# A change to a kernel

A Trainium2 kernel in raw Bass. Each change is traced through the code before it is run; then its result is given, and at the end why.

## The inputs

From the reference program:

~~~python
D_MODEL = 1024
BATCH = 1
SEQ = 256
DEPTH = 2
MLA_HEADS = 8
MLA_NOPE = 64
MLA_ROPE = 32
MLA_QK = MLA_NOPE + MLA_ROPE
MLA_V = 64
MLA_Q_RANK = 384
MLA_KV_RANK = 256
ROPE_BASE = 10000.0
Q_BLOCK = 128
GLA_HEADS = 4
GLA_DK = 64
GLA_DV = 128
GLA_GATE_RANK = 16
GLA_TAU = 16.0
GLA_CHUNK = 64
S5_CH = 512
S5_GROUP = 16
S5_GROUPS = S5_CH // S5_GROUP
S5_STATE = 64
S5_DT_MIN = 0.001
S5_DT_MAX = 0.1
N_BRANCH = 3
BRANCH_W = 512
D_FF = 4 * D_MODEL
EPS = 1e-6
IN_SIZES = (MLA_Q_RANK, MLA_KV_RANK, MLA_ROPE,
            GLA_HEADS * GLA_DK, GLA_HEADS * GLA_DK, GLA_HEADS * GLA_DV, GLA_GATE_RANK, GLA_HEADS * GLA_DV,
            S5_CH,
            N_BRANCH * D_MODEL)
D_IN = sum(IN_SIZES)
DEPTH_2 = 1
HEAD_DIM = 64
HEADS_PER_GROUP = 8
DILATED_GROUPS = ((128, 1), (512, 4), (2048, 16))
N_GROUPS = len(DILATED_GROUPS)
N_ATTN_HEADS = N_GROUPS * HEADS_PER_GROUP
ATTN_W = N_ATTN_HEADS * HEAD_DIM
ATTN_OUT_W = HEADS_PER_GROUP * HEAD_DIM
BLOCK = 128
RMS_EPS = 1e-6
def setup_inputs(seed=0):
    out = dict(first_inputs(seed))
    for name, value in second_inputs(seed + 1).items():
        if name != "x":
            out[name + "_2"] = value
    return out
def setup_inputs(seed=0):
    import zlib
    import numpy as np
    out = dict(_drawn_inputs(seed))
    spreads = {}
    factors = {'mla_q_norm_g': 8.0,
     'mla_kv_norm_g': 8.0,
     'mla_q_head_g': 8.0,
     'mla_k_head_g': 8.0,
     'gla_b_gate': 2.752,
     'gla_out_g': 5.876,
     's5_lam_re': 64.0,
     's5_b_re': 3.423,
     's5_b_im': 3.375,
     's5_c_re': 3.444,
     's5_c_im': 3.448,
     's5_b_glu': 48.772,
     'gate_b': 8.0,
     'rel_bias_table_2': 8.005,
     'b_glu_2': 18.075,
     'b_dw_2': 9.731,
     'b_conv_ln_2': 18.719,
     'b_conv_out_2': 12.407,
     'g_post_ffn_2': 8.524,
     'g_pre_mix_2': 6.216,
     'g_conv_ln_2': 6.663,
     'g_post_mix_2': 7.252}
    for name, (base, spread) in spreads.items():
        noise = np.random.default_rng([zlib.crc32(name.encode()), seed]).standard_normal(out[name].shape)
        drawn = base * np.exp(spread * noise) if base else spread * noise
        out[name] = __import__('jax').numpy.asarray(drawn.astype(out[name].dtype))
    for name, factor in factors.items():
        out[name] = (out[name] * factor).astype(out[name].dtype)
    return out
~~~

## The kernel

This version passes the check below. Parts that the changes do not touch are left out, as marked.

~~~python
import numpy as np
P = 128
T = 256
NT = T // P
DM = 1024
KD = DM // P
DEPTH = 2
HEADS, NOPE, ROPE, VD = 8, 64, 32, 64
QK = NOPE + ROPE
QR, KVR = 384, 256
GH, GDK, GDV, GRANK, CHUNK = 4, 64, 128, 16, 64
S5C, S5G, S5I, S5N = 512, 32, 16, 64
SJ = S5G * S5N // P
# ... lines 14 to 26 left out
Z_TILES = 19
# ... lines 28 to 32 left out
ROWS = {}
def _rows():
    at = 0
# ... lines 36 to 39 left out
        ROWS[name] = (at, n)
# ... lines 41 to 43 left out
def shape_constants():
    f = np.float32
    parts, where, at = [], {}, 0
# ... lines 47 to 109 left out
def build(nc, A, consts_dram, oneh_dram, where, out_dram, scratch):
# ... lines 111 to 118 left out
    NS = len(SLABS)
    I_Z, I_GV, I_GATE, I_UQ, I_GLU, I_UKV = 0, 19, 23, 39, 43, 45
    I_BRC, I_BRB, I_BRA, I_OUT, I_FF = 47, 55, 63, 67, 75
# ... lines 122 to 130 left out
    with ctx:
        def sb(name, shape, dt=f32, c=ctx):
            return c.enter_context(nc.sbuf_tensor(name, shape, dt))
        def sem(name):
            return ctx.enter_context(nc.semaphore(name))
# ... lines 136 to 140 left out
        sq = sb("sq", [P, KD, T])
# ... lines 142 to 151 left out
        rows = sb("rows", [P, P])
        cols = sb("cols", [P, P])
        def C(name, p0=0, p1=P):
            at, n = where[name]
            return cst[p0:p1, at:at + n]
        first = ExitStack()
        Z = sb("Z", [P, Z_TILES + 1, T], c=first)
        gv = sb("gv", [P, NT, BR], c=first)
        G = sb("G", [P, 3 * KD, T], c=first)
        AR = sb("AR", [P, 8192], c=first)
        WK = sb("WK", [P, 4608], c=first)
        o_hi = sb("o_hi", [P, 5, T], f32r, c=first)
        o_lo = sb("o_lo", [P, 5, T], f32r, c=first)
        dtr = sb("dtr", [SJ, 2 + P], c=first)
# ... lines 166 to 173 left out
        wg = Z[0:GRANK, Z_TILES, :]
# ... lines 175 to 177 left out
        Vt = AR[:, 4096:5120].rearrange("p (b n) -> p b n", b=NT)
# ... lines 179 to 197 left out
        ps = ctx.enter_context(nc.psum_tensor("ps", [P, 8 * 512], f32))
        def bank(i):
            return ps[:, 512 * i:512 * i + 512]
        def pair(i):
            return bank(i).rearrange("p (a t) -> p a t", a=2)
        PG = [bank(i) for i in range(PG_BANKS)]
        PY = bank(3)
        PA = [bank(4 + i) for i in range(4)]
# ... lines 206 to 209 left out
        used = sig("used", NS, 1)
# ... lines 211 to 215 left out
        vec_in = sig("vec_in", 16 * (len(ROWS) + 2))
# ... lines 217 to 221 left out
        sq_ok = sig("sq_ok", 2)
        ss_ok = sig("ss_ok", 2)
# ... lines 224 to 226 left out
        hl_ok = sig("hl_ok", 3)
# ... lines 228 to 244 left out
        pt_ok = sig("pt_ok", 8)
        pv_ps = sig("pv_ps", 4)
        gates_t = sig("gates_t", 2)
        oh_pair = sig("oh_pair", 4)
        ol_pair = sig("ol_pair", 4)
# ... lines 250 to 283 left out
        x_end = sig("x_end", 1, 1)
# ... lines 285 to 289 left out
        def col(name, i=0, p0=0, p1=P):
            at = ROWS[name][0] + i
# ... lines 292 to 297 left out
        L = DEPTH
        J_GLU, J_Q, J_K, J_V, J_GATE, J_AO, J_CO, J_MO, J_FF = 0, 16, 28, 40, 52, 68, 72, 80, 88
        V_GLU, V_Q, V_K, V_V, V_GATE, V_FF = 0, 8, 14, 20, 26, 34
        NC2 = FFN2 // 256
        second = ExitStack()
        q2 = sb("q2", [P, 12, T], c=second)
        k2 = sb("k2", [P, 12, T], c=second)
        v2 = sb("v2", [P, NT, ATTN_W], c=second)
# ... lines 306 to 309 left out
        o2_hi = sb("o2_hi", [P, 4, T], f32r, c=second)
        o2_lo = sb("o2_lo", [P, 4, T], f32r, c=second)
        Sb = [sb(f"Sb{i}", [P, 768], c=second) for i in range(2)]
        PT2 = [sb(f"PT2{i}", [P, 768], c=second) for i in range(2)]
# ... lines 314 to 317 left out
        oneh = PT2[0][0:99, 0:384]
        tabl = PT2[0][0:99, 384:408]
        brow = PT2[1][0:24, 0:384]
        wdw = q2[0:CONVW, 0:4, :].rearrange("p a t -> p (a t)")
# ... lines 322 to 324 left out
        tab_in = sig("tab_in", 0)
        vec2_in = sig("vec2_in", 0)
        brow_ps = sig("brow_ps", 0)
        brow_ok = sig("brow_ok", 0)
        brow_out = sig("brow_out", 0)
        bb_in = sig("bb_in", 0)
        cols2_ps = sig("cols2_ps", 0)
# ... lines 332 to 334 left out
        s2_rd = sig("s2_rd", 0)
# ... lines 336 to 339 left out
        pt2_ok = sig("pt2_ok", 0)
        pv2_ps = sig("pv2_ps", 0)
        o2h_ok = sig("o2h_ok", 0)
        o2l_ok = sig("o2l_ok", 0)
# ... lines 344 to 364 left out
        def col2(name, i=0):
            at = ROWS2[name][0] + i
            return cols[:, at:at + 1]
# ... lines 368 to 370 left out
        def up2_at(c):
            return J_FF if c == 0 else J_FF + 6 * c - 2
        def down2_at(c):
# ... lines 374 to 397 stand in the diff
                    band = bass.AP(scratch.tensor, 0, [[1, P], [384, 24], [1, 2 * P]])
                    sp.dma_start(BB[:, :, :], band).then_inc(bb_in.s, 16)
            sp.wait_ge(fin_ok.s, 1)
            sp.dma_start(out_dram[0].rearrange("(b p) n -> p b n", p=P), out_v).then_inc(stored.s, 16)
            sp.wait_ge(stored.s, 16)
        def pool_second(pool):
            for i in range(N2):
                _, _, kt, _, n = SL2[i]
                pool.wait_ge(hi_done.s, hi_done(L, i + 1))
                pool.wait_ge(used.s, used(L, max(i - RING + 1, 0)))
                nc.gpsimd.tensor_tensor(out=w_lo[i % RING][:, 0:kt * n], in0=raw[i % RING][:, 0:kt * n],
                                        in1=w_hi[i % RING][:, 0:kt * n], op=ALU.subtract).then_inc(lo_done.s, 1)
        def act_second(act):
# ... lines 411 to 417 left out
            def prep(upto):
                while ready[0] < min(upto, N2):
                    i = ready[0]
                    _, _, kt, _, n = SL2[i]
                    act.wait_ge(loaded[i % RING].s, loaded[i % RING](L, 16 * (i // RING + 1)))
                    act.wait_ge(used.s, used(L, max(i - RING + 1, 0)))
                    A_(w_hi[i % RING][:, 0:kt * n], raw[i % RING][:, 0:kt * n], ACT.Copy).then_inc(hi_done.s, 1)
                    ready[0] += 1
            def evacuate(u, last, writes):
                prep(last + RING)
                act.wait_ge(used.s, used(L, last + 1))
# ... lines 429 to 436 left out
            def pre_norm(k, slab):
                A_(sq[:, :, :], xT[:, :, :], ACT.Square).then_inc(sq_ok.s, 1)
                prep(slab)
                act.wait_ge(ss_ok.s, ss_ok(L, k))
                rms(PA[0][:, 0:T], DM, rs[:, 0:T]).then_inc(rs_ok.s, 1)
                act.wait_ge(hf_ok.s, hf_ok(L, 1 if k == 1 else 4))
                A_(h_hi[:, :, :], sq[:, :, :], ACT.Copy).then_inc(hh_ok.s, 1)
            def post_norm(k):
                A_(sq[:, :, :], PAall.rearrange("p (a t) -> p a t", t=T), ACT.Square).then_inc(post_sq.s, 1)
                act.wait_ge(post_ss.s, k)
                rms(PY[:, 0:T], DM, rs[:, 0:T]).then_inc(post_rs.s, 1)
            act.wait_ge(x_end.s, x_end(L, 0))
            pre_norm(1, 2)
            act.wait_ge(cols2_ok.s, 1)
            for j in range(KD):
                b = pair((V_GLU + j) % 3)
                if j >= 2:
                    act.wait_ge(glu_ok.s, j - 1)
                evacuate(V_GLU + j, J_GLU + 2 * j + 1, [
# ... lines 456 to 458 left out
            for r, (V0, J0, dst) in enumerate(((V_Q, J_Q, q2), (V_K, J_K, k2))):
                for u in range(6):
                    src = PG[(V0 + u) % 3].rearrange("p (n c) -> p n c", c=P)
                    d = dst[:, 2 * u:2 * u + 2, :].rearrange("p a t -> p (a t)").rearrange("p (n c) -> p n c", c=P)
                    evacuate(V0 + u, J0 + 2 * u + 1, [(d, src if r else reverse(src), ACT.Copy, {})])
            for u in range(6):
                evacuate(V_V + u, J_V + 2 * u + 1,
                         [(v2[:, :, 256 * u:256 * u + 256], pair((V_V + u) % 3), ACT.Copy, {})])
            def gate(u):
                evacuate(V_GATE + u, J_GATE + 2 * u + 1,
                         [(G2[:, 2 * u:2 * u + 2, :], pair((V_GATE + u) % 3), ACT.Tanh, dict(scale=0.5))])
            def exps(n):
                w = 3 * P * (n % 2 + 1)
# ... lines 472 to 490 stand in the diff
            act.wait_ge(xc_ok.s, 1)
            A_(sq[:, :, :], CA[:, :, :], ACT.Square).then_inc(lsq_ok.s, 1)
            act.wait_ge(ln_ps.s, 1)
            rms(PY[:, 0:T], DM, rs[:, 0:T], "eps_ln").then_inc(ln_rs.s, 1)
# ... lines 495 to 501 left out
            act.wait_ge(hf_ok.s, hf_ok(L, 2))
            A_(h_hi[:, :, :], CA[:, :, :], ACT.Copy, scale=0.5).then_inc(hh_ok.s, 1)
            prep(J_MO + 2)
            act.wait_ge(hf_ok.s, hf_ok(L, 3))
            A_(h_hi[:, :, :], G2[:, 0:KD, :], ACT.Copy, scale=0.5).then_inc(hh_ok.s, 1)
            prep(J_FF + 2)
            act.wait_ge(used.s, used(L, J_MO + KD))
            post_norm(1)
            act.wait_ge(post_ok.s, 1)
            pre_norm(2, J_FF + 2)
            for c in range(NC2):
# ... lines 513 to 516 left out
                if c == 0:
                    act.wait_ge(o2l_ok.s, 4)
# ... lines 519 to 522 left out
            act.wait_ge(used.s, used(L, N2))
            post_norm(2)
        def dve_second(dve):
# ... lines 526 to 531 left out
            def tt(out, a, b, op):
                return V.tensor_tensor(out=out, in0=a, in1=b, op=op)
            def stt(out, a, s, b, op0, op1):
                return V.scalar_tensor_tensor(out=out, in0=a, scalar=s, in1=b, op0=op0, op1=op1)
            def pre_norm(k, gain):
                dve.wait_ge(rs_ok.s, rs_ok(L, k))
                for j in range(KD):
                    ins = stt(sq[:, j, :], xT[:, j, :], col2(gain, j), rs[:, 0:T], ALU.mult, ALU.mult)
                ins.then_inc(hf_ok.s, 1)
                f = 1 if k == 1 else 4
                dve.wait_ge(hh_ok.s, hh_ok(L, f))
                tt(h_lo[:, :, :], sq[:, :, :], h_hi[:, :, :], ALU.subtract).then_inc(hl_ok.s, 1)
                dve.wait_ge(hl_ok.s, hl_ok(L, f))
            def post_norm(k, gain):
                dve.wait_ge(post_rs.s, k)
                for j in range(KD):
                    ins = stt(sq[:, j, :], PAall[:, T * j:T * j + T], col2(gain, j), rs[:, 0:T], ALU.mult, ALU.mult)
# ... lines 549 to 556 stand in the diff
            link(V.tensor_scalar(nb2[:, 0:8], cols[:, a:a + 8], 0.5, None, ALU.mult))
# ... lines 558 to 566 stand in the diff
                stt(Up[:, j, CONVW - 1:], fr[:, j % 2, 1, :], 1.0, fr[:, j % 2, 0, :], ALU.add, ALU.mult)\
                    .then_inc(glu_ok.s, 1)
            dve.wait_ge(glu_ok.s, KD)
            for j in range(KD):
# ... lines 571 to 576 left out
                ins = V.tensor_scalar(CA[:, j, :], CA[:, j, :], 0.5, col2("b_dw", j), ALU.mult, ALU.add)
            ins.then_inc(conv_ok.s, 1)
            def maxima(n):
                b = n % 2
# ... lines 581 to 587 stand in the diff
                dve.wait_ge(s2_rd.s, n + 1)
                link(V.tensor_reduce(st2[:, b:b + 1], Sb[b][:, 0:3 * w], AX.X, ALU.max))
                V.tensor_scalar(st2[:, 2 + n:3 + n], st2[:, b:b + 1], -1.0, None, ALU.mult).then_inc(mx2_ok.s, 1)
            def normalise(n):
                w = 3 * P * (n % 2 + 1)
                dve.wait_ge(p2_ex.s, n + 1)
# ... lines 594 to 599 stand in the diff
                if n + 1 < 16:
                    if n >= 1:
# ... lines 602 to 612 stand in the diff
            dve.wait_ge(xc_ok.s, 1)
            dve.wait_ge(ln_rs.s, 1)
            for j in range(KD):
                ins = stt(CA[:, j, :], CA[:, j, :], col2("g_conv_ln", j), rs[:, 0:T], ALU.mult, ALU.mult)
# ... lines 617 to 619 left out
            dve.wait_ge(hh_ok.s, hh_ok(L, 2))
            stt(h_lo[:, :, :], CA[:, :, :], 0.5, h_hi[:, :, :], ALU.mult, ALU.subtract).then_inc(hl_ok.s, 1)
            dve.wait_ge(used.s, used(L, J_AO + 4))
# ... lines 623 to 626 left out
            dve.wait_ge(used.s, used(L, J_CO + KD))
# ... lines 628 to 633 left out
            dve.wait_ge(hh_ok.s, hh_ok(L, 3))
            stt(h_lo[:, :, :], g, 0.5, h_hi[:, :, :], ALU.mult, ALU.subtract).then_inc(hl_ok.s, 1)
            dve.wait_ge(hl_ok.s, hl_ok(L, 3))
            post_norm(1, "g_post_mix")
            pre_norm(2, "g_pre_ffn")
            for c in range(NC2):
                th, gt, up_ = ffb[c % 2]
                dve.wait_ge(evac.s, evac(L, V_FF + 2 * c + 2))
                if c >= 2:
                    dve.wait_ge(used.s, used(L, down2_at(c - 2) + 2))
# ... lines 644 to 646 left out
                stt(f_lo[c % 2][:, :, :], gt, 0.5, f_hi[c % 2][:, :, :], ALU.mult, ALU.subtract).then_inc(ff2_ok.s, 1)
# ... lines 648 to 650 left out
        def pe_second(pe):
            MM = nc.tensor.matmul
            ones = C("ones")
            def split_mm(out, w, x, first_k, last_k, skip=False):
                MM(out, w[0], x[0], start=first_k, stop=False, skip_group_check=skip)
                MM(out, w[0], x[1], start=False, stop=False, skip_group_check=skip)
                return MM(out, w[1], x[0], start=False, stop=last_k, skip_group_check=skip)
            def weights(i):
                pe.wait_ge(lo_done.s, lo_done(L, i + 1))
                return slab2(i, w_hi), slab2(i, w_lo)
            def free(u):
                pe.wait_ge(evac.s, evac(L, max(u - PG_BANKS + 1, 0)))
# ... lines 663 to 669 left out
            def sums(x, n, out):
                for j in range(n):
                    last = MM(out, ones, x[:, j, :], start=j == 0, stop=j == n - 1)
                return last
            def tiles(J0, V0, lo, hi):
                for t in range(lo, hi):
                    u = V0 + t // 2
# ... lines 677 to 695 stand in the diff
                u = V_V + t // 2
                wh, wl = weights(J_V + t)
                if t % 2 == 0:
                    free(u)
                for b in range(NT):
                    out = pair(u % 3)[:, b, P * (t % 2):P * (t % 2) + P]
# ... lines 702 to 704 left out
                                        k == 0, k == KD - 1)
                last.then_inc(used.s, 1)
            def scores(n):
                h, b = n // 2, n % 2
                w = P * (b + 1)
                rr_ = slice(64 * (h % 2), 64 * (h % 2) + 64)
                if n:
# ... lines 712 to 718 stand in the diff
            scores(0)
            for n in range(16):
                h, b = n // 2, n % 2
                w = P * (b + 1)
                if n + 1 < 16:
                    scores(n + 1)
                pe.wait_ge(p2_ok.s, n + 1)
# ... lines 726 to 736 stand in the diff
                m = 3 * (b + 1)
                for i in range(m):
                    g, kb = i // (b + 1), i % (b + 1)
                    c = HD2 * (8 * g + h)
                    last = MM(PY[64 * (h % 2):64 * (h % 2) + 64, P * b:P * b + P], v2[:, kb, c:c + HD2],
                              PT2[b][:, P * i:P * i + P], start=i == 0, stop=i == m - 1)
                if n % 4 == 3:
                    last.then_inc(pv2_ps.s, 1)
            pe.wait_ge(o2l_ok.s, 4)
            for s in range(4):
                for m in range(2):
                    last = product(J_AO + s, pair(4 + s)[:, m, :], P * m, o2_hi, o2_lo)
                last.then_inc(used.s, 1)
            pe.wait_ge(conv_ok.s, 1)
            sums(CA, KD, PY[:, 0:T]).then_inc(mu_ps.s, 1)
            pe.wait_ge(lsq_ok.s, 1)
            sums(sq, KD, PY[:, 0:T]).then_inc(ln_ps.s, 1)
            pe.wait_ge(hl_ok.s, hl_ok(L, 2))
            pe.wait_ge(ao_ok.s, 1)
            for m in range(KD):
                product(J_CO + m, PAall[:, T * m:T * m + T], 0, h_hi, h_lo).then_inc(used.s, 1)
            pe.wait_ge(hl_ok.s, hl_ok(L, 3))
            for m in range(KD):
                product(J_MO + m, PAall[:, T * m:T * m + T], 0, h_hi, h_lo).then_inc(used.s, 1)
            pe.wait_ge(post_sq.s, 1)
            sums(sq, KD, PY[:, 0:T]).then_inc(post_ss.s, 1)
            pe.wait_ge(sq_ok.s, sq_ok(L, 2))
            sums(sq, KD, PA[0][:, 0:T]).then_inc(ss_ok.s, 1)
            pe.wait_ge(hl_ok.s, hl_ok(L, 4))
            def up(c):
                for s in range(2):
                    u = V_FF + 2 * c + s
                    free(u)
                    for m in range(2):
                        product(up2_at(c) + 2 * s + m, pair(u % 3)[:, m, :], 0, h_hi, h_lo).then_inc(used.s, 1)
            up(0)
            for c in range(NC2):
# ... lines 774 to 776 left out
                if c == 0:
                    pe.wait_ge(rs_ok.s, rs_ok(L, 2))
                for k in range(2):
# ... lines 780 to 785 left out
                    last.then_inc(used.s, 1)
            pe.wait_ge(post_sq.s, 2)
            sums(sq, KD, PY[:, 0:T]).then_inc(post_ss.s, 1)
            pe.wait_ge(post_ok.s, 2)
            for b in range(NT):
                for j in range(KD):
                    last = nc.tensor.transpose(PAall[:, DM * b + P * j:DM * b + P * j + P],
                                               xT[:, j, P * b:P * b + P], C("ident"))
            last.then_inc(fin_ps.s, 1)
        def y_take(dve, l, g, stt):
            dve.wait_ge(y_ps.s, y_ps(l, g + 1))
            stt(sq[:, g, :], Z[:, Z_SU + g, :], col("s5_d", g), PY[:, 0:T], ALU.mult, ALU.add)\
# ... lines 798 to 800 left out
        def _(sp):
            sp.wait_ge(rows_zero.s, 1)
            sp.dma_start(cst[:, :], consts_dram).then_inc(consts_in.s, 16)
            xv = sq[:, :, :].rearrange("p a t -> p (a t)").rearrange("p (b n) -> p b n", b=NT)
# ... lines 805 to 830 stand in the diff
                                mat = A[name][one].rearrange("o (j g) n i -> (o g) n j i", g=2)[g]
                                sp.dma_start(Bn[64 * g:64 * g + 64, r, :, :], mat).then_inc(mat_in.s, 16)
                        for r, name in enumerate(("s5_c_re", "s5_c_im")):
                            mat = A[name][one].rearrange("o (q g) i n -> (o g i) q n", q=4)
                            sp.dma_start(Cn[:, r, :, :], mat).then_inc(mat_in.s, 16)
# ... lines 836 to 841 stand in the diff
            with pool.Fori(0, DEPTH) as l:
                for i in range(NS):
                    _, _, kt, _, n = SLABS[i]
                    pool.wait_ge(hi_done.s, hi_done(l, i + 1))
                    pool.wait_ge(used.s, used(l, max(i - RING + 1, 0)))
                    nc.gpsimd.tensor_tensor(out=w_lo[i % RING][:, 0:kt * n], in0=raw[i % RING][:, 0:kt * n],
                                            in1=w_hi[i % RING][:, 0:kt * n], op=ALU.subtract)\
# ... lines 849 to 851 left out
        def _(act):
# ... lines 853 to 860 left out
            with act.Fori(0, DEPTH) as l:
                step[0] = 0
                ready = [0]
                def prep(upto):
                    while ready[0] < min(upto, NS):
# ... lines 866 to 868 left out
                        act.wait_ge(used.s, used(l, max(i - RING + 1, 0)))
# ... lines 870 to 872 left out
                def evacuate(u, last, writes):
                    prep(last + RING)
                    act.wait_ge(used.s, used(l, last + 1))
# ... lines 876 to 882 left out
                def norm_part(k, slab):
                    A_(sq[:, :, :], xT[:, :, :], ACT.Square).then_inc(sq_ok.s, 1)
                    prep(slab)
                    act.wait_ge(ss_ok.s, ss_ok(l, k + 1))
                    rms(PA[0][:, 0:T], DM, rs[:, 0:T]).then_inc(rs_ok.s, 1)
                act.wait_ge(xt_ok.s, 1)
                act.wait_ge(x_end.s, x_end(l, 0))
                act.wait_ge(vec_in.s, vec_in(l, vec_in.per))
                A_(dtr[:, 0:2], dtr[:, 0:2], ACT.Exp).then_inc(dt_row.s, 1)
                norm_part(0, 2)
                act.wait_ge(hf_ok.s, hf_ok(l, 1))
                A_(h_hi[:, :, :], sq[:, :, :], ACT.Copy).then_inc(hh_ok.s, 1)
# ... lines 895 to 923 left out
                for r, dst in enumerate((BT, CT)):
                    act.wait_ge(bc_ps.s, bc_ps(l, r + 1))
                    src = ps[:, 2048 + 1024 * r:3072 + 1024 * r]
# ... lines 927 to 967 left out
                A_(e1[:, :, :], e1[:, :, :], ACT.Ln, bias=C("one")).then_inc(gg_ex.s, 1)
                prep(I_BRC)
                def head_rms(k, dst, U):
                    for b in range(4):
                        act.wait_ge(qk_ss.s, qk_ss(l, 4 * k + b + 1))
                        A_(dst[0:QK, 2 * b:2 * b + 2, :].rearrange("p h t -> p (h t)"), PG[(U + b) % 3][0:QK, :],
                           ACT.Ln, scale=1.0 / QK, bias=C("eps", 0, QK)).then_inc(evac.s, 1)
# ... lines 975 to 978 left out
                for s in range(2):
                    for i in range(2):
# ... lines 981 to 984 left out
                        act.wait_ge(used.s, used(l, I_UKV + s + 1))
# ... lines 986 to 1000 left out
                for i in range(4):
                    act.wait_ge(used.s, used(l, I_BRC + i + 1))
# ... lines 1003 to 1005 left out
                A_(keT.rearrange("p b a c -> p (b a c)"), PA[1], ACT.Copy).then_inc(keT_ok.s, 1)
                act.wait_ge(go_ps.s, go_ps(l, 1))
                A_(sq[:, 0:4, :].rearrange("p a t -> p (a t)"), ps[:, 3072:4096], ACT.Square).then_inc(gs_sq.s, 1)
# ... lines 1009 to 1012 left out
                link(A_(d, ps[:, 2048:3072], ACT.Ln, scale=1.0 / GDV, bias=C("eps")), l)
# ... lines 1014 to 1016 left out
                act.wait_ge(used.s, used(l, I_UKV + 2))
                act.wait_ge(of_ok.s, of_ok(l, 4))
                A_(o_hi[:, 0:4, :], sq[:, 0:4, :], ACT.Copy).then_inc(oh_ok.s, 1)
                prep(I_BRB + 2)
                gate(10)
                def exps(n):
                    pr, b = n // 2, n % 2
                    act.wait_ge(mx_ok.s, mx_ok(l, n + 1))
                    w = P * (b + 1)
                    for hh in range(2):
                        ins = A_(Pb[n % 2][:, hh * w:hh * w + w], PA[n % 2][:, hh * w:hh * w + w], ACT.Exp,
# ... lines 1028 to 1047 stand in the diff
                act.preload_act_table_set("natural_log_exp_and_others")
                prep(I_OUT + 2)
                act.wait_ge(hf_ok.s, hf_ok(l, 2))
                A_(h_hi[:, :, :], G[:, 0:KD, :], ACT.Copy, scale=0.5).then_inc(hh_ok.s, 1)
                prep(I_OUT + RING)
                for i in range(KD):
                    if i < KD - 1:
                        act.wait_ge(used.s, used(l, I_OUT + i + 1))
# ... lines 1056 to 1059 left out
                A_(h_hi[:, :, :], sq[:, :, :], ACT.Copy).then_inc(hh_ok.s, 1)
                for c in range(NCH):
                    if c >= 2:
                        act.wait_ge(ff_sq.s, ff_sq(l, c - 1))
                    evacuate(U_FF + c, up_at(c) + 1,
                             [(fr[:, c % 2, :, :], pair((U_FF + c) % 3), ACT.Relu, {})])
# ... lines 1066 to 1069 left out
        def _(dve):
# ... lines 1071 to 1077 left out
            def tt(out, a, b, op):
                return V.tensor_tensor(out=out, in0=a, in1=b, op=op)
            def stt(out, a, s, b, op0, op1):
                return V.scalar_tensor_tensor(out=out, in0=a, scalar=s, in1=b, op0=op0, op1=op1)
            def split_lo(dst, src, src_hi):
                return tt(dst, src, src_hi, ALU.subtract)
            def norm_apply(l, k, gain, flag_k):
# ... lines 1085 to 1089 left out
                split_lo(h_lo[:, :, :], sq[:, :, :], h_hi[:, :, :]).then_inc(hl_ok.s, 1)
                dve.wait_ge(hl_ok.s, hl_ok(l, flag_k))
            V.memset(rows[:, :], 0.0).then_inc(rows_zero.s, 1)
# ... lines 1093 to 1098 left out
            with dve.Fori(0, DEPTH) as l:
# ... lines 1100 to 1167 left out
                for r, m in enumerate(("pair", "npair")):
                    for g in range(2):
                        at = where[m][0] + g
# ... lines 1171 to 1294 left out
                for n in (1, 2):
                    src = d1 if n == 1 else d0[:, 1, :, :]
# ... lines 1297 to 1318 left out
                split_lo(o_lo[:, 0:4, :], sq[:, 0:4, :], o_hi[:, 0:4, :]).then_inc(ol_ok.s, 1)
# ... lines 1320 to 1322 left out
                cosb = C("rope_cos", NOPE, QK).unsqueeze(1).to_broadcast([ROPE, HEADS, T])
                sinb = C("rope_sin", NOPE, QK).unsqueeze(1).to_broadcast([ROPE, HEADS, T])
# ... lines 1325 to 1328 left out
                def maxima(n):
# ... lines 1330 to 1332 left out
                    s2 = PA[n % 2][:, 0:2 * w].rearrange("p (h k) -> p h k", h=2)
                    diag = s2[:, :, w - P:w]
                    link(tt(diag, diag, C("causal").unsqueeze(1).to_broadcast([P, 2, P]), ALU.min))
# ... lines 1336 to 1338 left out
                def normalise(n):
                    w = P * (n % 2 + 1)
                    dve.wait_ge(p_ex.s, p_ex(l, n + 1))
                    link(V.reciprocal(st[:, 40 + 2 * (n % 2):42 + 2 * (n % 2)], st[:, 24 + 2 * n:26 + 2 * n]))
                    for hh in range(2):
                        v = Pb[n % 2][:, hh * w:hh * w + w]
# ... lines 1345 to 1358 stand in the diff
                stt(h_lo[:, :, :], G[:, 0:KD, :], 0.5, h_hi[:, :, :], ALU.mult, ALU.subtract).then_inc(hl_ok.s, 1)
                dve.wait_ge(used.s, used(l, I_OUT + KD))
                tt(xT[:, :, :], xT[:, :, :], PAall.rearrange("p (a t) -> p a t", t=T), ALU.add)\
# ... lines 1362 to 1364 left out
                for c in range(NCH):
                    f = fr[:, c % 2, :, :]
                    dve.wait_ge(evac.s, evac(l, U_FF + c + 1))
                    if c >= 2:
                        dve.wait_ge(used.s, used(l, down_at(c - 2) + 2))
                    link(tt(f, f, f, ALU.mult))
                    link(V.tensor_copy(f_hi[c % 2][:, :, :], f))
                    split_lo(f_lo[c % 2][:, :, :], f, f_hi[c % 2][:, :, :]).then_inc(ff_sq.s, 1)
                dve.wait_ge(used.s, used(l, NS))
                tt(xT[:, :, :], xT[:, :, :], PAall.rearrange("p (a t) -> p a t", t=T), ALU.add)\
                    .then_inc(x_end.s, 1)
                dve.wait_ge(x_end.s, x_end(l, 1))
# ... lines 1377 to 1379 left out
        def _(pe):
            MM = nc.tensor.matmul
            def split_mm(out, w, x, first_k, last_k, skip=False):
                a = MM(out, w[0], x[0], start=first_k, stop=False, skip_group_check=skip)
# ... lines 1384 to 1405 left out
            with pe.Fori(0, DEPTH) as l:
                ones = C("ones")
                def sums(x, n, out, p1=P):
                    for j in range(n):
                        last = MM(out, ones[0:p1, 0:p1], x[:, j, :], start=j == 0, stop=j == n - 1)
                    return last
                def gates(lo, hi):
                    for i in range(lo, hi):
# ... lines 1414 to 1417 left out
                        product(l, gate_slab(i), pair(u % 3)[:, i % 2, :], 0, P, h_hi, h_lo).then_inc(used.s, 1)
# ... lines 1419 to 1421 left out
                nc.tensor.transpose(PA[1][:, 0:N_ROWS], rows[0:N_ROWS, :], C("ident", 0, N_ROWS)[:, 0:N_ROWS])
                nc.tensor.transpose(PA[1][:, P:P + SJ], dtr[:, 2:2 + P], C("ident", 0, SJ)[:, 0:SJ])\
# ... lines 1424 to 1477 left out
                def drive(g):
                    if g:
                        pe.wait_ge(bu_rd.s, bu_rd(l, g))
                    for j in range(4):
                        rr_ = slice(32 * j, 32 * j + 32)
# ... lines 1483 to 1549 left out
                        last = nc.tensor.transpose(PA[1][:, c:c + P], e3[:, t, P * b:P * b + P], C("ident"))
# ... lines 1551 to 1554 left out
                for h in range(GH):
                    t, par = h // 2, h % 2
                    rr_ = slice(64 * par, 64 * par + 64)
# ... lines 1558 to 1562 left out
                for n in range(3):
                    rr_ = slice(64 * (n % 2), 64 * (n % 2) + 64)
# ... lines 1565 to 1573 left out
                for h in range(GH):
                    t, par = h // 2, h % 2
                    rr_ = slice(64 * par, 64 * par + 64)
# ... lines 1577 to 1600 left out
                def scores(n):
                    pr, b = n // 2, n % 2
                    w = P * (b + 1)
                    if n >= 2:
                        pe.wait_ge(p_ex.s, p_ex(l, n - 1))
                    for hh in range(2):
                        h = 2 * pr + hh
                        last = MM(PA[n % 2][:, hh * w:hh * w + w], q[0:QK, h, P * b:P * b + P], kk[0:QK, h, 0:w],
                                  start=True, stop=True)
                    last.then_inc(s_ps.s, 1)
                pe.wait_ge(qk_ok.s, qk_ok(l, 2))
                scores(0)
                scores(1)
                for n in range(8):
                    pr, b = n // 2, n % 2
# ... lines 1616 to 1619 left out
                    for hh in range(2):
                        for kb in range(b + 1):
                            c = P * (hh * (b + 1) + kb)
                            last = nc.tensor.transpose(PA[2 + n % 2][:, c:c + P],
                                                       Pb[n % 2][:, hh * w + P * kb:hh * w + P * kb + P], C("ident"))
                    last.then_inc(pt_ps.s, 1)
                    if n == 2:
                        gates(22, 24)
                    if n + 2 < 8:
                        scores(n + 2)
                    pe.wait_ge(pt_ok.s, pt_ok(l, n + 1))
                    if b == 0 and n:
                        pe.wait_ge(ol_pair.s, ol_pair(l, pr))
                    for hh in range(2):
                        h = 2 * pr + hh
                        for kb in range(b + 1):
                            c = P * (hh * (b + 1) + kb)
                            last = MM(PY[64 * hh:64 * hh + 64, P * b:P * b + P], Vt[:, kb, VD * h:VD * h + VD],
                                      PTs[n % 2][:, c:c + P], start=kb == 0, stop=kb == b)
                    if b:
                        last.then_inc(pv_ps.s, 1)
                pe.wait_ge(ol_pair.s, ol_pair(l, 4))
                branch(I_BRA, o_hi, o_lo)
                pe.wait_ge(hl_ok.s, hl_ok(l, 2))
                for m in range(KD):
                    i = I_OUT + m
                    weights(l, i)
                    last = product(l, i, PAall[:, T * m:T * m + T], 0, P, h_hi, h_lo).then_inc(used.s, 1)
                pe.wait_ge(sq_ok.s, sq_ok(l, 2))
                sums(sq, KD, PA[0][:, 0:T]).then_inc(ss_ok.s, 1)
                pe.wait_ge(hl_ok.s, hl_ok(l, 3))
                def up(c):
                    for m in range(2):
# ... lines 1653 to 1656 left out
                        product(l, i, pair((U_FF + c) % 3)[:, m, :], 0, P, h_hi, h_lo).then_inc(used.s, 1)
                up(0)
                for c in range(NCH):
# ... lines 1660 to 1664 left out
                    for k in range(2):
# ... lines 1666 to 1672 left out
                        last.then_inc(used.s, 1)
# ... lines 1674 to 1676 left out
HD2, ATTN_W, CONVW, FFN2 = 64, 1536, 31, 2816
EPS_LN = 1e-5
ROWS2 = {}
def _rows2():
    at = 0
    for name, n in (("g_pre_mix", 8), ("b_glu", 16), ("b_dw", 8), ("g_conv_ln", 8), ("b_conv_ln", 8),
                    ("b_conv_out", 8), ("g_post_mix", 8), ("g_pre_ffn", 8), ("g_post_ffn", 8)):
        ROWS2[name] = (at, n)
        at += n
    return at
N_ROWS2 = _rows2()
# ... lines 1688 to 1724 left out
def kernel(**inputs):
# ... lines 1726 to 1732 left out
    arrays, A = {"shape_constants_dram": table}, {}
    consts = nc.dram_tensor("shape_constants_dram", table.shape, f32, kind="ExternalInput").ap()
    for name in _INS + _INS2:
        a = _np.ascontiguousarray(inputs[name])
        arrays[f"in_{name}_dram"] = a
        A[name] = nc.dram_tensor(f"in_{name}_dram", a.shape, _mybir.dt.from_np(a.dtype), kind="ExternalInput").ap()
    out = nc.dram_tensor("out_dram", (1, T, DM), f32, kind="ExternalOutput").ap()
    arrays["distance_table_dram"] = distance_table()
    oneh = nc.dram_tensor("distance_table_dram", (99, 408), f32, kind="ExternalInput").ap()
# ... lines 1742 to 1745 left out
~~~

## The check

Each version is built for the chip and then run in the instruction-level simulator with its race detector on. The run must end, and the outputs must be finite and agree with the reference within bounds. A version can fail by a data race, a semaphore race, a deadlock, NaN or inf, wrong values, a read of memory that it has not written, or a refusal by the build. The simulator fills memory that was never written with NaN and refuses most reads of bytes that still belong to an earlier tile.

## Change 1, to the kernel above

~~~diff
--- before.py
+++ after.py
@@ -374,24 +374,29 @@
             return J_FF + 6 * c + (8 if c < NC2 - 1 else 4)
         def reverse(a):
             return a[:, :, ::-1]
+        S_AT, PT_AT = 2048, 3072
+        def o2_ps(pr):
+            return reverse(PY[:, 0:T].rearrange("p (n c) -> p n c", c=P))
         def sp_second(sp):
-            sp.wait_ge(x_end.s, x_end(L, 0))
-            sp.dma_start(oneh, oneh_dram[:, 0:384]).then_inc(tab_in.s, 16)
-            sp.dma_start(tabl, oneh_dram[:, 384:408]).then_inc(tab_in.s, 16)
-            sp.wait_ge(tab_in.s, 32)
-            for g in range(3):
-                sp.dma_start(tabl[33 * g:33 * g + 32, 8 * g:8 * g + 8], A["rel_bias_table_2"][:, 8 * g:8 * g + 8])\
-                  .then_inc(tab_in.s, 16)
-            for name, (at, n) in ROWS2.items():
-                src = A[name + "_2"][0:1].rearrange("o (j p) -> (o j) p", p=P)
-                sp.dma_start(rows[at:at + n, :], src).then_inc(vec2_in.s, 16)
-            sp.dma_start(wdw, A["w_dw_2"][0]).then_inc(vec2_in.s, 16)
             for i in range(N2):
                 w, r0, kt, c0, n = SL2[i]
                 sp.wait_ge(lo_done.s, lo_done(L, max(i - RING + 1, 0)))
                 src = A[w + "_2"][0, r0:r0 + kt * P, c0:c0 + n].rearrange("(k p) n -> p k n", p=P)
                 sp.dma_start(slab2(i, raw), src).then_inc(loaded[i % RING].s, 16)
-                if i == 8:
+                if i == 1:
+                    for name, (at, n_) in ROWS2.items():
+                        src = A[name + "_2"][0:1].rearrange("o (j p) -> (o j) p", p=P)
+                        sp.dma_start(rows[at:at + n_, :], src).then_inc(vec2_in.s, 16)
+                if i == 2:
+                    sp.wait_ge(x_end.s, x_end(L, 0))
+                    sp.dma_start(oneh, oneh_dram[:, 0:384]).then_inc(tab_in.s, 16)
+                    sp.dma_start(tabl, oneh_dram[:, 384:408]).then_inc(tab_in.s, 16)
+                    sp.wait_ge(tab_in.s, 32)
+                    for g in range(3):
+                        sp.dma_start(tabl[33 * g:33 * g + 32, 8 * g:8 * g + 8],
+                                     A["rel_bias_table_2"][:, 8 * g:8 * g + 8]).then_inc(tab_in.s, 16)
+                    sp.dma_start(wdw, A["w_dw_2"][0]).then_inc(tab_in.s, 16)
+                if i == 10:
                     sp.wait_ge(brow_ok.s, 1)
                     sp.dma_start(scratch, brow).then_inc(brow_out.s, 16)
                     sp.wait_ge(brow_out.s, 16)
@@ -472,19 +477,21 @@
                 act.wait_ge(mx2_ok.s, n + 1)
                 A_(Sb[n % 2][:, 0:w], Sb[n % 2][:, 0:w], ACT.Exp, bias=st2[:, 2 + n:3 + n],
                    accum_out=st2[:, 20 + n:21 + n]).then_inc(p2_ex.s, 1)
+            def take_pair(pr):
+                act.wait_ge(pv2_ps.s, pr + 1)
+                A_(o2_hi[:, pr, :].rearrange("p (n c) -> p n c", c=P), o2_ps(pr), ACT.Copy).then_inc(o2h_ok.s, 1)
             exps(0)
             for n in range(16):
                 w = 3 * P * (n % 2 + 1)
                 if n + 1 < 16:
                     exps(n + 1)
+                if n % 4 == 0 and n:
+                    take_pair(n // 4 - 1)
                 act.wait_ge(pt2_ps.s, n + 1)
-                A_(PT2[n % 2][:, 0:w], ps[:, 3072:3072 + w], ACT.Copy).then_inc(pt2_ok.s, 1)
-                if n % 2 == 0:
+                A_(PT2[n % 2][:, 0:w], ps[:, PT_AT:PT_AT + w], ACT.Copy).then_inc(pt2_ok.s, 1)
+                if n % 2 == 1:
                     gate(n // 2)
-                if n % 4 == 3:
-                    act.wait_ge(pv2_ps.s, n // 4 + 1)
-                    A_(o2_hi[:, n // 4, :].rearrange("p (n c) -> p n c", c=P),
-                       reverse(PY[:, 0:T].rearrange("p (n c) -> p n c", c=P)), ACT.Copy).then_inc(o2h_ok.s, 1)
+            take_pair(3)
             prep(J_AO + 4)
             act.wait_ge(mu_ps.s, 1)
             A_(rs[:, T:2 * T], PY[:, 0:T], ACT.Copy, scale=1.0 / DM).then_inc(mu_ok.s, 1)
@@ -549,8 +556,6 @@
                 link(ins)
                 tt(xT[:, :, :], xT[:, :, :], sq[:, :, :], ALU.add).then_inc(post_ok.s, 1)
                 dve.wait_ge(post_ok.s, k)
-            dve.wait_ge(brow_ps.s, 1)
-            V.tensor_copy(brow, PA[1][0:24, 0:384]).then_inc(brow_ok.s, 1)
             dve.wait_ge(cols2_ps.s, 1)
             link(V.tensor_copy(cols[:, 0:N_ROWS2], PA[2][:, 0:N_ROWS2]))
             a = ROWS2["b_glu"][0] + KD
@@ -558,9 +563,12 @@
             a = ROWS2["b_conv_ln"][0]
             V.tensor_scalar(nb2[:, 8:16], cols[:, a:a + 8], 0.5, None, ALU.mult).then_inc(cols2_ok.s, 1)
             dve.wait_ge(cols2_ok.s, 1)
+            pre_norm(1, "g_pre_mix")
+            dve.wait_ge(brow_ps.s, 1)
+            V.tensor_copy(brow, PA[1][0:24, 0:384]).then_inc(brow_ok.s, 1)
+            dve.wait_ge(cols2_ps.s, 2)
             V.tensor_copy(wc[:, :, :].rearrange("p j k -> p (j k)"), PA[3][:, 0:KD * CONVW]).then_inc(cols2_ok.s, 1)
             dve.wait_ge(cols2_ok.s, 2)
-            pre_norm(1, "g_pre_mix")
             link(V.memset(Up[:, :, 0:CONVW - 1], 0.0))
             for j in range(KD):
                 dve.wait_ge(evac.s, evac(L, V_GLU + j + 1))
@@ -581,7 +589,7 @@
                 w = P * (b + 1)
                 h = n // 2
                 dve.wait_ge(s2_ps.s, n + 1)
-                S3 = ps[:, 2048:2048 + 3 * w].rearrange("p (g k) -> p g k", g=3)
+                S3 = ps[:, S_AT:S_AT + 3 * w].rearrange("p (g k) -> p g k", g=3)
                 bias = BB[:, :, :].rearrange("p (g h) k -> p h g k", g=3)[:, h, :, 2 * P - w:2 * P]
                 dst = Sb[b][:, 0:3 * w].rearrange("p (g k) -> p g k", g=3)
                 stt(dst, S3, 0.125, bias, ALU.mult, ALU.add).then_inc(s2_rd.s, 1)
@@ -594,6 +602,10 @@
                 link(V.reciprocal(st2[:, 40 + n:41 + n], st2[:, 20 + n:21 + n]))
                 V.tensor_scalar(Sb[n % 2][:, 0:w], Sb[n % 2][:, 0:w], st2[:, 40 + n:41 + n], None, ALU.mult)\
                     .then_inc(p2_ok.s, 1)
+            def pair_lo(pr):
+                dve.wait_ge(o2h_ok.s, pr + 1)
+                o3 = [x[:, pr, :].rearrange("p (n c) -> p n c", c=P) for x in (o2_lo, o2_hi)]
+                tt(o3[0], o2_ps(pr), o3[1], ALU.subtract).then_inc(o2l_ok.s, 1)
             dve.wait_ge(bb_in.s, 16)
             maxima(0)
             for n in range(16):
@@ -602,11 +614,9 @@
                         dve.wait_ge(pt2_ps.s, n)
                     maxima(n + 1)
                 normalise(n)
-                if n % 4 == 3:
-                    dve.wait_ge(o2h_ok.s, n // 4 + 1)
-                    o3 = [x[:, n // 4, :].rearrange("p (n c) -> p n c", c=P) for x in (o2_lo, o2_hi)]
-                    tt(o3[0], reverse(PY[:, 0:T].rearrange("p (n c) -> p n c", c=P)), o3[1], ALU.subtract)\
-                        .then_inc(o2l_ok.s, 1)
+                if n % 4 == 0 and n:
+                    pair_lo(n // 4 - 1)
+            pair_lo(3)
             dve.wait_ge(mu_ok.s, 1)
             tt(CA[:, :, :], CA[:, :, :], rs[:, T:2 * T].unsqueeze(1).to_broadcast([P, KD, T]), ALU.subtract)\
                 .then_inc(xc_ok.s, 1)
@@ -677,19 +687,21 @@
                     if t % 2 == 0:
                         free(u)
                     product(J0 + t, pair(u % 3)[:, t % 2, :], 0, h_hi, h_lo).then_inc(used.s, 1)
-            pe.wait_ge(tab_in.s, 16 * 5)
             pe.wait_ge(x_end.s, x_end(L, 0))
+            pe.wait_ge(vec2_in.s, 16 * len(ROWS2))
+            nc.tensor.transpose(PA[2][:, 0:N_ROWS2], rows[0:N_ROWS2, :], C("ident", 0, N_ROWS2)[:, 0:N_ROWS2])\
+                .then_inc(cols2_ps.s, 1)
+            pe.wait_ge(sq_ok.s, sq_ok(L, 1))
+            sums(sq, KD, PA[0][:, 0:T]).then_inc(ss_ok.s, 1)
+            pe.wait_ge(hl_ok.s, hl_ok(L, 1))
+            tiles(J_GLU, V_GLU, 0, 4)
+            pe.wait_ge(tab_in.s, 16 * 6)
             MM(PA[1][0:24, 0:384], tabl, oneh, start=True, stop=True).then_inc(brow_ps.s, 1)
-            pe.wait_ge(vec2_in.s, 16 * (len(ROWS2) + 1))
-            nc.tensor.transpose(PA[2][:, 0:N_ROWS2], rows[0:N_ROWS2, :], C("ident", 0, N_ROWS2)[:, 0:N_ROWS2])
             for j in range(KD):
                 last = nc.tensor.transpose(PA[3][:, CONVW * j:CONVW * j + CONVW], wdw[:, P * j:P * j + P],
                                            C("ident", 0, CONVW)[:, 0:CONVW])
             last.then_inc(cols2_ps.s, 1)
-            pe.wait_ge(sq_ok.s, sq_ok(L, 1))
-            sums(sq, KD, PA[0][:, 0:T]).then_inc(ss_ok.s, 1)
-            pe.wait_ge(hl_ok.s, hl_ok(L, 1))
-            tiles(J_GLU, V_GLU, 0, 16)
+            tiles(J_GLU, V_GLU, 4, 16)
             tiles(J_Q, V_Q, 0, 12)
             tiles(J_K, V_K, 0, 12)
             for t in range(12):
@@ -712,7 +724,8 @@
                     pe.wait_ge(s2_rd.s, n)
                 for g in range(3):
                     t = (8 * g + h) // 2
-                    last = MM(ps[:, 2048 + w * g:2048 + w * g + w], q2[rr_, t, P * b:P * b + P], k2[rr_, t, 0:w],
+                    at = S_AT + w * g
+                    last = MM(ps[:, at:at + w], q2[rr_, t, P * b:P * b + P], k2[rr_, t, 0:w],
                               start=True, stop=True)
                 last.then_inc(s2_ps.s, 1)
             pe.wait_ge(evac.s, evac(L, V_V + 6))
@@ -726,11 +739,10 @@
                 if n:
                     pe.wait_ge(pt2_ok.s, n)
                 for i in range(3 * (b + 1)):
-                    last = nc.tensor.transpose(ps[:, 3072 + P * i:3072 + P * i + P], Sb[b][:, P * i:P * i + P],
+                    last = nc.tensor.transpose(ps[:, PT_AT + P * i:PT_AT + P * i + P], Sb[b][:, P * i:P * i + P],
                                                C("ident"))
                 last.then_inc(pt2_ps.s, 1)
-                if b == 0:
-                    tiles(J_GATE, V_GATE, n, n + 2)
+                tiles(J_GATE, V_GATE, n, n + 1)
                 pe.wait_ge(pt2_ok.s, n + 1)
                 if n % 4 == 0 and n:
                     pe.wait_ge(o2l_ok.s, n // 4)
@@ -805,26 +817,27 @@
             sp.dma_start(xv, A["x"][0].rearrange("(b p) n -> p b n", p=P)).then_inc(x_in.s, 16)
             with sp.Fori(0, DEPTH) as l:
                 one = bass.ds(l, 1)
-                for n_, (name, (at, n)) in enumerate(ROWS.items()):
-                    src = A[name][one]
-                    if name.startswith("s5_lam"):
-                        src = src.rearrange("o (j g) n -> (o j) (g n)", g=2)
-                    elif name == "s5_d":
-                        src = src.rearrange("o (q g) i -> (o q) (g i)", q=4)
-                    elif "head_g" in name:
-                        pass
-                    else:
-                        src = src.rearrange("o (j p) -> (o j) p", p=P)
-                    if n_ == 0:
-                        sp.wait_ge(x_end.s, x_end(l, 0))
-                    sp.dma_start(rows[at:at + n, 0:src.shape[1]], src).then_inc(vec_in.s, 16)
-                sp.dma_start(dtr[:, 0:2], A["s5_log_dt"][one].rearrange("o (j g) -> (o j) g", g=2))\
-                  .then_inc(vec_in.s, 16)
-                sp.dma_start(wg, A["gla_w_gate"][one].rearrange("o r n -> (o r) n")).then_inc(vec_in.s, 16)
+                def vectors():
+                    for name, (at, n) in ROWS.items():
+                        src = A[name][one]
+                        if name.startswith("s5_lam"):
+                            src = src.rearrange("o (j g) n -> (o j) (g n)", g=2)
+                        elif name == "s5_d":
+                            src = src.rearrange("o (q g) i -> (o q) (g i)", q=4)
+                        elif "head_g" in name:
+                            pass
+                        else:
+                            src = src.rearrange("o (j p) -> (o j) p", p=P)
+                        sp.dma_start(rows[at:at + n, 0:src.shape[1]], src).then_inc(vec_in.s, 16)
+                    sp.dma_start(dtr[:, 0:2], A["s5_log_dt"][one].rearrange("o (j g) -> (o j) g", g=2))\
+                      .then_inc(vec_in.s, 16)
+                    sp.dma_start(wg, A["gla_w_gate"][one].rearrange("o r n -> (o r) n")).then_inc(vec_in.s, 16)
                 def load(i):
                     w, r0, kt, c0, n = SLABS[i]
                     src = A[w][one, r0:r0 + kt * P, c0:c0 + n].rearrange("o (k p) n -> (o p) k n", p=P)
                     sp.wait_ge(lo_done.s, lo_done(l, max(i - RING + 1, 0)))
+                    if i == 3:
+                        sp.wait_ge(x_end.s, x_end(l, 0))
                     if i == 4:
                         for r, name in enumerate(("s5_b_re", "s5_b_im")):
                             for g in range(2):
@@ -836,6 +849,8 @@
                     sp.dma_start(slab_w(i, raw), src).then_inc(loaded[i % RING].s, 16)
                 for i in range(NS):
                     load(i)
+                    if i == 1:
+                        vectors()
             sp_second(sp)
         @block.gpsimd
         def _(pool):
@@ -1028,20 +1043,23 @@
                                  bias=st[:, 8 + 2 * n + hh:9 + 2 * n + hh], scale=QK ** -0.5,
                                  accum_out=st[:, 24 + 2 * n + hh:25 + 2 * n + hh])
                     ins.then_inc(p_ex.s, 1)
+                def take_pair(pr):
+                    act.wait_ge(pv_ps.s, pv_ps(l, pr + 1))
+                    A_(o_hi[:, pr, :], PY[:, 0:T], ACT.Copy).then_inc(oh_pair.s, 1)
                 exps(0)
                 for n in range(8):
                     if n + 1 < 8:
                         exps(n + 1)
+                    if n == 0:
+                        act.wait_ge(used.s, used(l, I_BRB + 4))
+                    elif n % 2 == 0:
+                        take_pair(n // 2 - 1)
                     act.wait_ge(pt_ps.s, pt_ps(l, n + 1))
                     w = 2 * P * (n % 2 + 1)
                     A_(PTs[n % 2][:, 0:w], PA[2 + n % 2][:, 0:w], ACT.Copy).then_inc(pt_ok.s, 1)
                     if n == 2:
                         gate(11)
-                    if n % 2:
-                        act.wait_ge(pv_ps.s, pv_ps(l, n // 2 + 1))
-                        act.wait_ge(used.s, used(l, I_BRB + 4))
-                        ins = A_(o_hi[:, n // 2, :], PY[:, 0:T], ACT.Copy)
-                        ins.then_inc(oh_pair.s, 1)
+                take_pair(3)
                 prep(I_BRA + RING)
                 act.wait_ge(evac.s, evac(l, U_GATE0 + 4))
                 A_(G[:, 0:KD, :], G[:, 0:KD, :], ACT.Tanh, scale=0.5).then_inc(gates_t.s, 1)
@@ -1345,14 +1363,17 @@
                         c = 40 + 2 * (n % 2) + hh
                         ins = V.tensor_scalar(v, v, st[:, c:c + 1], None, ALU.mult)
                     ins.then_inc(p_ok.s, 1)
+                def pair_lo(pr):
+                    dve.wait_ge(oh_pair.s, oh_pair(l, pr + 1))
+                    split_lo(o_lo[:, pr, :], PY[:, 0:T], o_hi[:, pr, :]).then_inc(ol_pair.s, 1)
                 maxima(0)
                 for n in range(8):
                     if n + 1 < 8:
                         maxima(n + 1)
                     normalise(n)
-                    if n % 2:
-                        dve.wait_ge(oh_pair.s, oh_pair(l, n // 2 + 1))
-                        split_lo(o_lo[:, n // 2, :], PY[:, 0:T], o_hi[:, n // 2, :]).then_inc(ol_pair.s, 1)
+                    if n % 2 == 0 and n:
+                        pair_lo(n // 2 - 1)
+                pair_lo(3)
                 dve.wait_ge(gates_t.s, gates_t(l, 2))
                 merge(0)
                 dve.wait_ge(hh_ok.s, hh_ok(l, 2))
~~~

### Trace

1. The hunks, in order.
- H1 (`sp_second`): adds `S_AT`, `PT_AT`, `o2_ps`. The `ROWS2` loads into `rows` move behind slab 1, ahead of the `x_end` wait. The table loads and `wdw` move behind slab 2, with `wdw` now on `tab_in`. The `brow` round trip moves from i == 8 to i == 10.
- H2 (`act_second`): the `o2_hi` copy out of `PY` moves to n = 4, 8, 12 and the end. `gate` moves to odd n.
- H3, H4 (`dve_second`): `pre_norm` moves before the `brow` and `wc` copies. A new wait `cols2_ps >= 2` is added.
- H5: `S_AT` replaces 2048.
- H6, H7: `pair_lo` (`o2_lo`, `PY`, `o2l_ok`) moves to n = 4, 8, 12 and the end.
- H8 (`pe_second`): the `rows` transpose comes first and increments `cols2_ps`. The table matmul and `wdw` transposes follow four GLU tiles and wait for `tab_in >= 96`.
- H9, H10: constants are named. One gate tile is issued per n.
- H11, H12 (first SP loop): the loads into `rows`, `dtr`, `wg` move behind slab 1. The `x_end(l, 0)` wait moves to `load(3)`.
- H13, H14: the first-part `o_hi` and `o_lo` pair copies are delayed by one trip.

2. Counts in H1 and H8. `ROWS2` has 9 names, so `vec2_in` reaches 144, and PE waits `16 * len(ROWS2)` = 144. `tab_in` receives 2 + 3 + 1 = 6 DMAs, giving 96 = `16 * 6`. At `sp.wait_ge(tab_in.s, 32)` only two DMAs have been issued on it, so 32 means both landed. `cols2_ps` goes to 1 with the `rows` transpose and to 2 with the last `wdw` transpose; DVE waits for 1 before reading `PA[2]` and for 2 before reading `PA[3]`. Every count matches.

3. H11: do the vector loads still follow the previous layer's reads? For l = 1 SP now runs `load(0)`, `load(1)`, `vectors()`, `load(2)`, then `x_end(1, 0)`. The only wait before `vectors()` is `sp.wait_ge(lo_done.s, lo_done(l, max(i - RING + 1, 0)))`, which for i = 0 and 1 is `lo_done(1, 0)` (RING of 2 would give the same): Pool has finished the last slab of layer 0. Pool's last slab, NS − 1, waited `used(0, NS - RING)`, incremented by a PE matmul of the feed-forward. That matmul stands in PE's program after the transpose of `rows` and after `pe.wait_ge(hl_ok.s, hl_ok(l, 3))`, a DVE increment late in the layer. The Trainium skill, "PSUM — Partial Sum Buffer", states that matmuls start and complete in program order, so PE's reads of `rows`, `dtr` and `wg` in layer 0 are over. `wg` lies in `Z[:, Z_TILES, :]`, tile 19, beyond the 19 Z tiles. DVE's read of `dtr` is left out. On the printed lines the overwrite is ordered.

4. Can the `vec_in` wait be met by mixed layers? Layer 1's increments follow `lo_done(1, 0)`, far behind `act.wait_ge(vec_in.s, vec_in(l, vec_in.per))` of layer 0, through `hi_done`. For l = 0, `sp.wait_ge(rows_zero.s, 1)` still precedes the loads. No cycle arises: `load(0)` and `load(1)` need only `lo_done(l, 0)`. The same chain, `lo_done(L, 0)`, orders the early `ROWS2` loads into `rows` in H1.

5. H1: the slab loads 0 to 2 now precede `x_end(L, 0)`. `raw` slots are guarded by `lo_done`, as within a layer. `oneh`, `tabl` (in `PT2[0]`) and `wdw` (in `q2`) belong to the `second` tensors and stay behind `sp.wait_ge(x_end.s, x_end(L, 0))`. Deadlock at i == 10: `brow_ok` needs `brow_ps`, which needs four GLU tiles (slabs 0 to 3, already issued) and `tab_in` (issued at i == 2). DVE copies `brow` after `pre_norm`, whose `hl_ok` PE needs first. The chain resolves.

6. H8: is `wdw` overwritten before the transposes read it? The `q2` evacuation waits on `used(L, J_Q + 2u + 2)`, incremented by matmuls after the transposes. PSUM: `PA[0]` to `PA[3]` are banks 4 to 7, the GLU tiles use banks 0 to 2. Scores later write from column 2048 (banks 4, 5) and transposes from 3072 (banks 6, 7), behind `evac(L, V_V + 6)`. ACT's GLU evacuation j = 2 waits `glu_ok >= 1`, which DVE increments after its `brow` and `wc` copies, the latter waited on with `cols2_ok >= 2`. Those reads are finished in time.

7. H10 with H2: gate tiles. At n = 0 PE writes tile 0 into `pair(26 % 3)` half 0, at n = 1 tile 1 into half 1. ACT's `gate(0)` at n = 1 waits `used(L, J_GATE + 2)`, after both. PE issues tile n before `pe.wait_ge(pt2_ok.s, n + 1)`, and ACT increments `pt2_ok` before `gate`, so no cycle. At n = 6, `free(29)` needs `evac >= 27`, given by `gate(0)` at n = 1. At n = 15, tile 15 completes u = 33 and `gate(7)` takes it.

8. H2, H7: `PY` (bank 3) in the second part. At n = 3 PE increments `pv2_ps` to 1. At n = 4 ACT runs `exps(5)`, `take_pair(0)`, then the `PT2` copy. DVE runs `maxima(5)`, `normalise(4)`, `pair_lo(0)` after `o2h_ok >= 1`. PE at n = 4 issues `scores(5)`, waits `p2_ok >= 5`, transposes, waits `pt2_ok >= 5` and `o2l_ok >= 1`, then writes `PY`. `exps(5)` needs `maxima(5)`, which needs `scores(5)` and `pt2_ps >= 4`, both issued earlier. ACT, DVE and PE touch bank 3 in turn. At the end `take_pair(3)` and `pair_lo(3)` bring `o2l_ok` to 4, which PE waits for.

9. H13, H14: `PY` in the first part. At n = 2 ACT runs `exps(3)`, which needs `maxima(3)` and `scores(3)`; PE issues `scores(3)` at n = 1 after `p_ex >= 2`, given by `exps(1)`. `take_pair(0)` needs `pv_ps >= 1`, from PE's n = 1. DVE's `pair_lo(0)` follows `normalise(2)`, and PE waits `ol_pair(l, 1)` at n = 2 only after its transposes. Totals stay 4 for `oh_pair` and `ol_pair`.

10. The moved wait `act.wait_ge(used.s, used(l, I_BRB + 4))` now stands at n = 0 before the `PTs` copy. Does PE reach it without `pt_ok >= 1`? In the printed PE loop only `gates(22, 24)` increments `used`; the `I_BRB` branch call is not printed, nor are lines 1616 to 1619 inside the loop. The old code needed the same value at n = 1, before `oh_pair` could reach 1. The printed lines show no cycle. The wait still precedes every write of `o_hi`, which the branch reads.

11. Weighing. No hunk adds space or a new operand kind, and the semaphore totals agree. The riskiest new accesses are the early DMA writes into `rows`, `dtr` and `wg` without `x_end`, closed by `sp.wait_ge(lo_done.s, lo_done(l, max(i - RING + 1, 0)))` through Pool's `used` wait. A race on an unprinted `dtr` read and a deadlock at the moved `used` wait remain possible but are unsupported by printed lines. The version is expected to pass.

Verdict before the run: it passes the check (chance of passing: 72 in 100).

### Result

The version passed the check.

## Why change 1 passed

A near version failed with a data race:

~~~text
PsumBankConflict: PSUM bank conflict (core 0): Activation READ(ps) and the earlier PE WRITE(ps) both use PSUM bank 3, partitions 0-31, and nothing orders them: the earlier instruction is PE instruction #1805 and engine Activation is only synchronized with PE instructions through #1802.
Prior Instruction I-9155 :  PE Matmult wait:S[pt_ok]>=R[PE_tmp_9088] out=[dt.float32@ps_set+1792:[[4096, 64], [1, 128]]] in=[dt.float32@AR_set+6144:[[8192, 128], [1, 128]], dt.float32@AR_set+4224:[[8192, 128], [1, 64]]] start_tensor_calc=True stop_tensor_calc=True tile_size=(128, 64) tile_position=(0, 0) 
[cut]
~~~

From that version to this one (the hunks that bear on the fault; 7 others are left out):

~~~diff
--- before.py
+++ after.py
@@ -1046,9 +1046,13 @@
                 def take_pair(pr):
                     act.wait_ge(pv_ps.s, pv_ps(l, pr + 1))
-                    A_(o_hi[:, pr, :], pair(3)[:, pr % 2, :], ACT.Copy).then_inc(oh_pair.s, 1)
+                    A_(o_hi[:, pr, :], PY[:, 0:T], ACT.Copy).then_inc(oh_pair.s, 1)
                 exps(0)
                 for n in range(8):
                     if n + 1 < 8:
                         exps(n + 1)
+                    if n == 0:
+                        act.wait_ge(used.s, used(l, I_BRB + 4))
+                    elif n % 2 == 0:
+                        take_pair(n // 2 - 1)
                     act.wait_ge(pt_ps.s, pt_ps(l, n + 1))
                     w = 2 * P * (n % 2 + 1)
@@ -1056,8 +1060,4 @@
                     if n == 2:
                         gate(11)
-                    if n == 0:
-                        act.wait_ge(used.s, used(l, I_BRB + 4))
-                    elif n % 2 == 0:
-                        take_pair(n // 2 - 1)
                 take_pair(3)
                 prep(I_BRA + RING)
@@ -1366,5 +1366,5 @@
                 def pair_lo(pr):
                     dve.wait_ge(oh_pair.s, oh_pair(l, pr + 1))
-                    split_lo(o_lo[:, pr, :], pair(3)[:, pr % 2, :], o_hi[:, pr, :]).then_inc(ol_pair.s, 1)
+                    split_lo(o_lo[:, pr, :], PY[:, 0:T], o_hi[:, pr, :]).then_inc(ol_pair.s, 1)
                 maxima(0)
                 for n in range(8):
@@ -1650,11 +1650,11 @@
                         scores(n + 2)
                     pe.wait_ge(pt_ok.s, pt_ok(l, n + 1))
-                    if b == 0 and pr >= 2:
-                        pe.wait_ge(ol_pair.s, ol_pair(l, pr - 1))
+                    if b == 0 and n:
+                        pe.wait_ge(ol_pair.s, ol_pair(l, pr))
                     for hh in range(2):
                         h = 2 * pr + hh
                         for kb in range(b + 1):
                             c = P * (hh * (b + 1) + kb)
-                            last = MM(pair(3)[64 * hh:64 * hh + 64, pr % 2, P * b:P * b + P], Vt[:, kb, VD * h:VD * h + VD],
+                            last = MM(PY[64 * hh:64 * hh + 64, P * b:P * b + P], Vt[:, kb, VD * h:VD * h + VD],
                                       PTs[n % 2][:, c:c + P], start=kb == 0, stop=kb == b)
                     if b:
~~~

The easiest place to break is `PY`, PSUM bank 3, which PE writes and ACT and DVE read once the pair copies are delayed by a trip. The rule is in the message and in the Trainium skill, "PSUM — Partial Sum Buffer": two engines in one bank and quadrant collide even on different columns, so the guard goes by bank.

Here the bank is passed in turn. `take_pair` waits on `pv_ps`, `pair_lo` waits on `oh_pair`, and PE's next write at n = 2, 4, 6 stands behind `pe.wait_ge(ol_pair.s, ol_pair(l, pr))`.

The near version alternated halves, `pair(3)[:, pr % 2, :]`, and waited only `if b == 0 and pr >= 2`. At n = 2 PE had no `ol_pair` wait, and ACT ran `take_pair(0)` after incrementing `pt_ok`, the only wait printed on I-9155. That matmul writes at `ps_set+1792`, which is 1536 + 256, the second half of bank 3, so pr is odd. Its `AR_set+4224` is 4096 + 64·2, so kb = 0, h = 2, pr = 1; the output offset has no 128 for b, so b = 0 and n = 2. The read is cut from the message, and `take_pair(1)` waits on a `pv_ps` count given after that matmul, so the printed ACT read of bank 3 that fits is `take_pair(0)` on columns 1536 to 1791: disjoint bytes in the same bank. By the skill page such an overlap raises `PSUM_COLLISION` and corrupts reads; neither version was run on a chip.

The trace in hindsight. Step 9 decided it, naming PE's wait `ol_pair(l, 1)` at n = 2; step 8 closed the same chain on `o2l_ok`. Step 11 ranked the early DMA writes as riskiest, while the near run failed on bank 3. The counts 144, 96, `free(29)` needing 27 and u = 33 recompute correctly. One sentence of step 10 is false as written: the moved `used` wait precedes every `take_pair` write of `o_hi`, but not the earlier `A_(o_hi[:, 0:4, :], sq[:, 0:4, :], ACT.Copy)`, which stands before it in both versions. Steps 3, 5, 6 and 10 rested on left-out lines: DVE's `dtr` read, the `wg` read, `RING`, the write loop of `evacuate`, and the `I_BRB` branch call. The pass settles, for the simulator only, the doubts about a race on `dtr` and a deadlock at the moved `used` wait.

To carry over. When a PSUM evacuation is delayed, or a result is double-buffered in two halves of one bank, check that the next matmul into that bank waits for the last ACT or DVE read of the bank. Different columns of the same bank and quadrant give no separation.
